# A change to a kernel

A Trainium2 kernel in raw Bass. Each change is traced through the code before it is run; then its result is given, and at the end why.

## The inputs

From the reference program:

~~~python
D_MODEL = 1024
BATCH = 1
SEQ = 512
DEPTH = 1
N_GROUPS = 4
GROUP_WIDTH = D_MODEL // N_GROUPS
HEAD_DIM = 64
GROUP_HEADS = GROUP_WIDTH // HEAD_DIM
CONV_CH = GROUP_WIDTH
CONV_WIDTH = 3
NSA_HEADS = GROUP_HEADS
CMP_LEN = 32
CMP_STRIDE = 16
SLC_LEN = 64
N_SLC = 16
WINDOW = 512
CMP_HIDDEN = GROUP_WIDTH
MLA_HEADS = GROUP_HEADS
Q_LORA = 3 * GROUP_WIDTH // 4
KV_LORA = GROUP_WIDTH // 2
NOPE_DIM = HEAD_DIM
ROPE_DIM = HEAD_DIM // 2
V_DIM = HEAD_DIM
ROPE_THETA = 10000.0
SB_HEADS = GROUP_HEADS
N_BUCKETS = 32
MAX_DISTANCE = 128
D_FF = 4 * D_MODEL
Q_BLOCK = 128
EPS = 1e-6
A_SIZES = [CONV_CH] * 3
NSA_SIZES = [NSA_HEADS * HEAD_DIM] + [HEAD_DIM] * 6 + [3 * NSA_HEADS]
MLA_SIZES = [Q_LORA, KV_LORA, ROPE_DIM]
SB_SIZES = [SB_HEADS * HEAD_DIM] * 3
IN_SIZES = A_SIZES + NSA_SIZES + MLA_SIZES + SB_SIZES
IN_COLS = sum(IN_SIZES)
f32 = jnp.float32
RET_HEADS = 4
RET_DK = 128
RET_DV = 256
RET_CHUNK = 128
GLA_HEADS = 4
GLA_DK = 128
GLA_DV = 256
GLA_RANK = 16
def setup_inputs(seed=0):
    out = dict(first_inputs(seed))
    for name, value in second_inputs(seed + 1).items():
        if name != "x":
            out[name + "_2"] = value
    return out
def setup_inputs(seed=0):
    import zlib
    import numpy as np
    out = dict(_drawn_inputs(seed))
    spreads = {}
    factors = {'conv_b': 3.803,
     'nsa_q_norm': 7.627,
     'nsa_k_norm': 7.966,
     'mla_q_a_norm': 5.567,
     'mla_kv_norm': 3.912,
     'mla_q_norm': 6.123,
     'mla_k_norm': 5.59,
     'norm2_w': 2.71,
     'ret_norm_w_2': 28.0,
     'ret_norm_b_2': 64.0,
     'gla_b_alpha_2': 13.322,
     'gla_norm_w_2': 27.656,
     'attn_sinks_2': 45.512,
     'rel_bias': 3.444,
     'out_norm_w': 3.502,
     'norm_mix_pre_2': 4.314,
     'norm_mix_post_2': 8.0,
     'norm_ffn_pre_2': 7.184,
     'norm_ffn_post_2': 8.0}
    for name, (base, spread) in spreads.items():
        noise = np.random.default_rng([zlib.crc32(name.encode()), seed]).standard_normal(out[name].shape)
        drawn = base * np.exp(spread * noise) if base else spread * noise
        out[name] = __import__('jax').numpy.asarray(drawn.astype(out[name].dtype))
    for name, factor in factors.items():
        out[name] = (out[name] * factor).astype(out[name].dtype)
    return out
~~~

## The kernel

This version passes the check below. Parts that the changes do not touch are left out, as marked.

~~~python
from contextlib import ExitStack
import numpy as np
import concourse.bass as bass
from concourse import mybir
ALU = mybir.AluOpType
ACT = mybir.ActivationFunctionType
F32 = mybir.dt.float32
F32R = mybir.dt.float32r
AX = mybir.AxisListType.X
P = 128
T = 512
NT = T // P
D = 1024
KD = D // P
# ... lines 15 to 19 left out
NH = 4
# ... lines 21 to 29 left out
RAW = 3
SPL = 3
# ... lines 32 to 45 left out
def plan():
# ... lines 47 to 52 left out
    def together(names, src="h"):
        first = len(order)
# ... lines 55 to 111 left out
    part, ends = together(("kvc", "ksw"))
# ... lines 113 to 131 left out
    first = attention([halves(kind, pair, qt) for pair in range(2) for qt in range(NT) for kind in ("slc", "win")])
# ... lines 133 to 158 left out
    part, ends = together([("wout", c) for c in range(3)])
# ... lines 160 to 164 left out
    part, ends = together([("up1", 0, 0)])
# ... lines 166 to 193 left out
    part, ends = together([("rq", 0)])
# ... lines 195 to 231 left out
    for c in range(KD - 1):
        run([F(("wout2", c), "m"), ("sq", "post", c)])
    fm(("wout2", KD - 1), "m")
    order[-1] = ("out_end", ("wout2", KD - 1))
    run([("sq", "post", KD - 1), ("norm", "post"), ("res_half", "post", 0, 0), ("res_half", "post", 1, 0),
         ("u_half", "fpre", 0, 0), ("norm_right", "post"), ("u_half", "fpre", 1, 0),
         ("res_half", "post", 0, 1), ("res_half", "post", 1, 1), ("u_half", "fpre", 0, 1), ("u_half", "fpre", 1, 1),
         ("residual", "post", 2)])
    for c in range(2, KD):
        run([("residual", "post", c + 1)] * (c + 1 < KD) + [("u", "fpre", c)])
    first, kept, late, freed = ("fg", 0, 0), ("fg", 0, 1), ("fu", 0, 1), ("fu", 0, 0)
# ... lines 243 to 252 stand in the diff
            fm(("fg", half, c))
            fm(("fu", half, c))
        down(("down2", half), HALF2, "fpost")
    order.append(("norm", "fpost"))
    order.append(("last_add", "fpost"))
    return order, slots
# ... lines 259 to 269 stand in the diff
IN_PIECES = range(SLOTS["cqr"][0], SLOTS[("fu", 0, 1)][0] + 1)
HALVED = {name for step in ORDER if step[0] == "fmk" and step[-1] == "left" for name in step[1]}
LAST_USE = {}
for n, step in enumerate(ORDER):
    if step[0] in ("tm", "cmp_up") or step[0] == "fm" and step[1] not in TOGETHER:
        LAST_USE[SLOTS[step[1]][0]] = n
    elif step[0] == "fmk" and step[4] == KD:
        for name in step[1]:
            LAST_USE[SLOTS[name][0]] = n
# ... lines 279 to 285 stand in the diff
UNNORMED = ("n1", "n2", "pre_u", "fpre")
FROM_U = (("rq", 0), ("rk", 0), ("rq", 1))
FIRST_LOADS = 2
U_WEIGHT = {"n1": "norm1", "n2": "norm2", "pre_u": "pre", "fpre": "fpre"}
SEMAPHORES = """x_in0 x_in1 x_in2 x_in3 x_back ones_set r_cols mask_in mixer_in kv_in ksw_in kr_in kr_again mla_w zeros table_out sq_pe const_in wqb_in misc_in late_in alibi_in alibi_s bias_in y_out
# ... lines 291 to 297 stand in the diff
        self.at = {}
        self.n = {}
        self.sem = {}
    def did(self, name, *key, by=1):
        self.n[name] = self.n.get(name, 0) + by
        assert (name, key) not in self.at, (name, key)
        self.at[(name, key)] = self.n[name]
        return self.sem[name], by
    def after(self, name, *key):
        v = self.at.get((name, key)) or self.known.get((name, key))
        assert v or not self.known, (name, key)
        return self.sem[name], v or 1
# ... lines 310 to 313 left out
def _program(ctx, nc, a, known):
    C = Counts(known)
    did, after = C.did, C.after
    for name in SEMAPHORES:
        C.sem[name] = ctx.enter_context(nc.semaphore(name))
    for s in range(RAW):
        C.sem[f"w_landed{s}"] = ctx.enter_context(nc.semaphore(f"w_landed{s}"))
    for s in range(NW):
        C.sem[f"u_landed{s}"] = ctx.enter_context(nc.semaphore(f"u_landed{s}"))
    for b in range(8):
        for what in ("bank_full", "bank_free"):
            C.sem[f"{what}{b}"] = ctx.enter_context(nc.semaphore(f"{what}{b}"))
    def sb(name, shape, dt=F32):
        return ctx.enter_context(nc.sbuf_tensor(name, shape, dt))
    bank = [ctx.enter_context(nc.psum_tensor(f"bank{b}", [P, 512], F32)) for b in range(8)]
    x_sb = sb("x_sb", [P, KD, T])
    h_hi, h_lo = sb("h_hi", [P, KD, T], F32R), sb("h_lo", [P, KD, T], F32R)
    w_raw = sb("w_raw", [P, RAW, 1024])
    w_ring = [sb(name, [P, SPL, 1024], F32R) for name in ("w_hi_t", "w_lo_t")]
    par = sb("par", [P, -(-NPCOL // 32) * 32])
    small = sb("small", [P, 4, 8])
# ... lines 335 to 338 left out
    with nc.sbuf_tensor("sq_parts", [P, 3, T], F32R) as sq_r:
# ... lines 340 to 343 left out
    tmp = sb("tmp", [P, 2, T])
# ... lines 345 to 350 left out
    def sa(name, shape, dt=F32):
        return area.enter_context(nc.sbuf_tensor(name, shape, dt))
# ... lines 353 to 366 left out
    part = ExitStack()
    def sp_(name, shape, dt=F32):
        return part.enter_context(nc.sbuf_tensor(name, shape, dt))
# ... lines 370 to 377 left out
    def sm_(name, shape, dt=F32):
        return mla_first.enter_context(nc.sbuf_tensor(name, shape, dt))
# ... lines 380 to 390 left out
    def sn(name, shape, dt=F32):
        return nsa.enter_context(nc.sbuf_tensor(name, shape, dt))
# ... lines 393 to 411 left out
    w_fourth = sp_("w_fourth", [P, 2, 1024], F32R)
# ... lines 413 to 419 left out
    merged = sa("merged_t", [P, KD, T])
    sig = sa("sig", [P, 2, T])
    mixers = ExitStack()
    o_hl = [mixers.enter_context(nc.sbuf_tensor(n, [P, KD, T], F32R)) for n in ("o_hi", "o_lo")]
    inner = ExitStack()
    def si(name, shape, dt=F32):
        return inner.enter_context(nc.sbuf_tensor(name, shape, dt))
# ... lines 427 to 431 left out
    def sg(name, shape, dt=F32):
        return fp.enter_context(nc.sbuf_tensor(name, shape, dt))
# ... lines 434 to 436 left out
    fp.close()
# ... lines 438 to 443 left out
    fp.close()
# ... lines 445 to 447 left out
    inner.close()
    wq = si("wq", [P, 8, T])
    wk = si("wk", [P, 2, T])
    wv = si("wv", [P, NT, 256])
    alibi = si("alibi", [P, 16, 256])
    swa_o = wq
# ... lines 454 to 462 stand in the diff
    sig2, sig_g = si("sig2", [P, 2, T]), si("sig_g", [P, 2, T])
    inner.close()
    area.close()
    last_t = [sig2[:, 0], sig2[:, 1], sig_g[:, 0], sig_g[:, 1]]
    halves_t = [slice(0, T // 2), slice(T // 2, T)]
    last_f = ("down2", 1, KD - 1)
    chunks_of = lambda hi, lo: ([hi[:, c] for c in range(KD)], [lo[:, c] for c in range(KD)])
# ... lines 470 to 476 left out
    def full(name):
        b, k = tenants[name]
        return C.sem[f"bank_full{b}"], k + 1
    def evacuated(name):
        b, k = tenants[name]
        return C.sem[f"bank_free{b}"], k + 1
    def release(name):
        return C.sem[f"bank_free{tenants[name][0]}"], 1
    def ps(name):
        return bank[tenants[name][0]]
# ... lines 487 to 519 left out
    EPS_COL = {"eps": 0, "eps*64": 1, "eps*96": 2, "gn_eps": 3}
# ... lines 521 to 526 left out
    ring_order = [k for k in norm_order if k not in UNNORMED and k[0] != "mq"]
    ring_at = {k: i for i, k in enumerate(ring_order)}
# ... lines 529 to 535 left out
    def rstd(key):
        _, parts, cols, *_ = norms[key]
        if key in UNNORMED:
            return r_h[0:parts, 0:cols]
        return rstd_t[0:(P if key[0] == "mk" else parts), ring_at[key] % 3, 0:cols]
# ... lines 541 to 556 left out
    def att(u):
# ... lines 558 to 571 left out
        if kind == "mla":
            _, h, qt = u
            return dict(q=mq[:, h, qt * P:(qt + 1) * P], k=mk[:, h, 0:(qt + 1) * P], w=(qt + 1) * P,
                        factor=q_factor[:, qt, h:h + 1],
                        bias=causal[:, (NT - 1 - qt) * P:T],
# ... lines 577 to 579 left out
        _, c, hf, qt = u
# ... lines 581 to 603 left out
    SB_OFF = [0, 512, 896, 1152]
# ... lines 605 to 607 left out
    def _(pe):
        filled = list(range(8))
# ... lines 610 to 616 left out
        def fill(name, ins, keep=False):
            b = tenants[name][0]
            ins.then_inc(C.sem[f"bank_full{b}"], 1)
            if not keep:
                filled.append(b)
# ... lines 622 to 627 left out
        def mm(out, lhs, rhs, start, stop, **kw):
            return pe.matmul(out, lhs, rhs, start=start, stop=stop, **kw)
        def mm3(out, wh, wl, xh, xl, start, stop, **kw):
            mm(out, wh, xh, start, False, **kw)
            mm(out, wh, xl, False, False, **kw)
# ... lines 633 to 638 stand in the diff
            else:
                ins.then_inc(*did("slot_used", i))
                slot_done[i] = after("slot_used", i)
        def ms(key, n_src):
            srcs, parts, cols, one, *_ = norms[key]
            if key == "fpost":
                outs = [take(("ms", key, hf))[:, 0:T // 2] for hf in range(2)]
                pe.wait_ge(*after("sq_v", key, KD - 2))
                for hf in range(2):
                    mm(outs[hf], one[:], sq_sum[:, halves_t[hf]], True, False)
                for hf in range(2):
                    pe.wait_ge(*after("sq_s", key, KD - 1, hf))
                    fill(("ms", key, hf), mm(outs[hf], one[:], sq[:, sq_use[(key, KD - 1)] % 2, halves_t[hf]],
                                             False, True))
                return
            out = take(("ms", key))
            if key in IN_PARTS:
# ... lines 656 to 661 stand in the diff
                rhs = sq[0:parts, sq_use[(key, 0)] % 2, 0:cols]
            elif n_src == KD:
                pe.wait_ge(*after("sq_v", key, KD - 2))
                mm(out[:], one[:], sq_sum[:], True, False)
                pe.wait_ge(*after("sq_s", key, KD - 1))
                fill(("ms", key), mm(out[:], one[:], sq[:, sq_use[(key, KD - 1)] % 2], False, True))
                return
            else:
                pe.wait_ge(*after("sq_v", key, n_src - 1))
                rhs = sq_sum[0:parts, 0:cols]
            if key[0] == "mq":
# ... lines 673 to 675 left out
                fill(("ms", key), last)
                return
            rows = P if key[0] == "mk" else parts
            fill(("ms", key), mm(out[0:rows, 0:cols], one[0:parts, 0:rows], rhs, True, True))
# ... lines 680 to 686 left out
        for step in ORDER:
# ... lines 688 to 696 left out
            elif stage == "out_end":
# ... lines 698 to 703 left out
                def rows(hf, k0, k1):
                    side = halves_t[hf]
# ... lines 706 to 737 left out
            elif stage == "fmk":
# ... lines 739 to 744 left out
                if only in (["left"], ["right"]):
                    hf = only == ["right"]
                    side, tail = halves_t[hf], (0,) * (1 - hf)
# ... lines 748 to 802 left out
            elif stage == "tm":
                _, slot, name, cols, s, ns = step
# ... lines 805 to 1060 left out
            elif stage == "gla_turn":
                h = step[1]
                pe.wait_ge(*after("gla_v", "kd", h))
# ... lines 1064 to 1081 left out
            elif stage == "last_add":
# ... lines 1083 to 1085 left out
                for c in range(N_PE):
                    if c + 1 < N_PE:
                        plus_x(c + 1)
                    pe.wait_ge(*after("last_t", c))
# ... lines 1090 to 1106 left out
    def _(act):
        loaded = []
        def functions(which):
            if loaded[-1:] != [which]:
                loaded.append(which)
                if which == "exp_ln":
# ... lines 1113 to 1118 stand in the diff
            C.n["s_chain"] = C.n.get("s_chain", 0) + 1
            act.wait_ge(C.sem["s_chain"], C.n["s_chain"])
        def copy_out(name, dst, src_ap, scale=1.0):
            act.wait_ge(*full(name))
            act.activation(dst, src_ap, ACT.Copy, scale=scale).then_inc(*release(name))
        def ms_full(key):
            return full(("ms", key, 1) if key == "post" else ("ms", key))
# ... lines 1126 to 1133 left out
        def square(key, c):
            srcs, parts, cols, one, scale, eps, waits = norms[key]
# ... lines 1136 to 1138 left out
            if (key, c) == ("fpost", KD - 1):
                act.wait_ge(*full(last_f))
# ... lines 1141 to 1147 left out
            if key == "post":
                act.wait_ge(*full(("wout2", c)))
                src = ps(("wout2", c))[:]
# ... lines 1151 to 1155 left out
        def post_square(hf):
            c = KD - 1
            act.wait_ge(*full(("wout2", c, hf)))
            act.activation(sq[:, sq_use[("post", c)] % 2, halves_t[hf]], ps(("wout2", c, hf))[:, 0:T // 2], ACT.Square)\
               .then_inc(*did("sq_s", "post", c, hf))
        def post_copy(hf):
            c = KD - 1
            act.activation(merged[:, c, halves_t[hf]], ps(("wout2", c, hf))[:, 0:T // 2], ACT.Copy)\
               .then_inc(*release(("wout2", c, hf)))
        def post_rstd(hf):
            r_half = rstd("post")[:, halves_t[hf]]
            act.wait_ge(*full(("ms", "post", hf)))
            act.activation(r_half, ps(("ms", "post", hf))[:, 0:T // 2], ACT.Ln, scale=norms["post"][4],
                           bias=small[:, EPS_COL["eps"], 6:7]).then_inc(*release(("ms", "post", hf)))
            act.wait_ge(*evacuated(("ms", "post", hf)))
            act.activation(r_half, r_half, ACT.Exp, scale=-0.5).then_inc(*did("rstd", "post", hf))
        def norm(key):
            srcs, parts, cols, one, scale, eps, waits = norms[key]
            functions("exp_ln")
            if key == "post":
                sq_free(key, KD - 1)
                post_square(0)
                post_copy(0)
                act.wait_ge(*after("rstd_used", ring_order[ring_at[key] - 3]))
                post_rstd(0)
# ... lines 1181 to 1194 stand in the diff
                factor = q_factor[:, :, key[1]]
                act.activation(factor, ps(("ms", key))[:, 0:NT], ACT.Ln, scale=scale,
                               bias=small[:, EPS_COL[eps], 6:7]).then_inc(*release(("ms", key)))
                act.wait_ge(*evacuated(("ms", key)))
                act.activation(factor, factor, ACT.Exp, scale=-0.5).then_inc(*did("rstd", key))
                return
            rows = P if key[0] == "mk" else parts
            r = ring_at.get(key, 0)
            if r >= 3:
                act.wait_ge(*after("rstd_used", ring_order[r - 3]))
            if key == "n1":
                act.wait_ge(*after("table", "eps"))
            e = EPS_COL[eps]
            act.activation(rstd(key), ps(("ms", key))[0:rows, 0:cols], ACT.Ln, scale=scale,
                           bias=small[0:rows, e, 6:7]).then_inc(*release(("ms", key)))
            act.wait_ge(*evacuated(("ms", key)))
            act.activation(rstd(key), rstd(key), ACT.Exp, scale=-0.5).then_inc(*did("rstd", key))
# ... lines 1212 to 1214 left out
            t = a["table"].tensor
# ... lines 1216 to 1221 left out
        for at, step in enumerate(ORDER):
            stage = step[0]
            for i in HI_AT.get(at, ()):
                n = SPLIT.index(i)
                act.wait_ge(C.sem[f"w_landed{n % RAW}"], 16 * (n // RAW + 1))
                act.wait_ge(*slot_done[BEHIND[i]])
                act.activation(w_hi[RING[i]], w_raw[:, n % RAW], ACT.Copy).then_inc(*did("wa_hi", i))
            if stage == "norm":
                norm(step[1])
            elif stage == "sq_parts":
                key = step[1]
                act.wait_ge(*after("sq_v", key, len(norms[key][0]) - 1))
                act.activation(sum_high(key), sq_sum[:], ACT.Copy).then_inc(*did("sq_hi", key))
            elif stage == "bias_tables":
                for n in range(len(TAB)):
                    act.wait_ge(*evacuated(("tab", n)))
                act.dma_start(a["table"], tab[:]).then_inc(C.sem["table_out"], 16)
# ... lines 1239 to 1241 left out
            elif stage == "apply_h":
                for c in range(KD):
                    act.wait_ge(*(after("rstd_used", step[1]) if c == KD - 1 else after("h_t", step[1], c)))
                    act.activation(h_hi[:, c], tmp[:, c % 2], ACT.Copy).then_inc(*did("h_hi", step[1], c))
            elif stage == "norm_right":
                post_rstd(1)
            elif stage == "u_half":
                _, key, c, hf = step
                side, tail = halves_t[hf], (0,) * (1 - hf)
# ... lines 1251 to 1281 left out
                    t = a["table"].tensor
# ... lines 1283 to 1328 left out
                    act.activation(sig[:, n % 2], ps(name)[:], ACT.Sigmoid).then_inc(*did("gate_s", name))
# ... lines 1330 to 1385 left out
            elif stage == "cmp_up":
# ... lines 1387 to 1391 left out
                act.activation(cmp_t[rows], ps(("cmp_u", kv))[rows, 0:256], ACT.Exp,
                               scale=-1.0).then_inc(*did("cmp_s", kv))
# ... lines 1394 to 1456 left out
            elif stage == "sb_log":
                _, pair, kt = step
                w = T - kt * P
                for h in (2 * pair, 2 * pair + 1):
# ... lines 1461 to 1469 left out
                    act.activation(e, e, ACT.Ln, bias=1.0).then_inc(*did("sb_exp", h, kt))
            elif stage == "sb_exp":
                _, pair, kt = step
                w = T - kt * P
                for h in (2 * pair, 2 * pair + 1):
# ... lines 1475 to 1477 left out
                    act.activation(sb_a[:, h % 2, SB_OFF[kt]:SB_OFF[kt] + w], ps(("r", h, kt))[:, 0:w], ACT.Exp)\
                       .then_inc(*release(("r", h, kt)))
            elif stage == "sb_pv":
                copy_out(("sb_o", step[1]), y[:, 6 + step[1]], ps(("sb_o", step[1]))[:])
            elif stage == "swa_split":
                act.wait_ge(*full(("br", 1, KD - 1)))
                act.wait_ge(*evacuated(("swa_o", KD - 1)))
                for c in range(KD):
                    act.activation(o_hl[0][:, c], swa_o[:, c], ACT.Copy).then_inc(*did("o_hi", c))
            elif stage == "x_again":
                act.wait_ge(*full(("mla_o", 1) if step[1] == 0 else ("r", NH - 1, 0)))
                cc = slice(4 * step[1], 4 * step[1] + 4)
                act.dma_start(x_sb[:, cc], a["x"][:, cc]).then_inc(C.sem["x_back"], 16)
# ... lines 1491 to 1496 left out
            elif stage == "gla_decay":
# ... lines 1498 to 1503 left out
                chain(act.activation(g0, ps(("gz", h))[:], ACT.Abs, bias=col("b_alpha", h)))
                chain(act.activation(g0, g0, ACT.Exp, scale=-1.0))
                act.activation(g0, g0, ACT.Ln, bias=1.0).then_inc(*did("gla_s", "ln", h))
                act.wait_ge(*after("gla_v", "d", h))
                act.activation(g_eb, g_b, ACT.Exp).then_inc(*did("gla_s", "eb", h))
# ... lines 1509 to 1514 stand in the diff
            elif stage == "gla_turn":
                h = step[1]
                if h >= 1:
                    act.wait_ge(*full(("kv", h - 1, NGC - 2)))
                copy_out(("kdt", h), gk_t, ps(("kdt", h))[:].rearrange("p (m k) -> p m k", m=NT))
            elif stage == "gla_chunks":
                h = step[1]
                for e in range(2):
                    if h >= 1:
                        act.wait_ge(*after("gla_done", h - 1, e))
                    copy_out(("gla_o", h, e), mix_o[:, e], ps(("gla_o", h, e))[:])
    @block.vector
    def _(dve):
        def chain(ins):
            ins.then_inc(C.sem["v_chain"], 1)
            C.n["v_chain"] = C.n.get("v_chain", 0) + 1
            dve.wait_ge(C.sem["v_chain"], C.n["v_chain"])
        def own(name, *key):
            dve.wait_ge(*after(name, *key))
        def split(t, hi, lo, *event):
            chain(dve.tensor_copy(hi, t))
            dve.tensor_tensor(lo, t, hi.bitcast(F32), ALU.subtract).then_inc(*did(*event))
            own(*event)
        def squares(key, c):
            srcs, parts, cols, *_ = norms[key]
            if 0 < c < KD - (key not in IN_PARTS):
                own("sq_s", key, c)
                b = [sq[0:parts, sq_use[(key, x)] % 2, 0:cols] for x in (c - 1, c)]
                if c == 1:
                    for k2 in reversed(norm_order[:norm_at[key]]):
                        if len(norms[k2][0]) > 1:
                            dve.wait_ge(*full(("ms", k2, 1) if k2 == "post" else ("ms", k2)))
# ... lines 1547 to 1549 left out
                dve.tensor_tensor(sq_sum[0:parts, 0:cols], b[0] if c == 1 else sq_sum[0:parts, 0:cols], b[1],
                                  ALU.add).then_inc(*did("sq_v", key, c))
        def scaled(key, dst, src, w, parts=P):
            return dve.scalar_tensor_tensor(out=dst, in0=src, scalar=w, in1=rstd(key), op0=ALU.mult, op1=ALU.mult)
        def hidden_low(half, c):
            own("hid_s", ("up1", half, c))
            dve.tensor_tensor(hid1[1][:, c], r1[:, (half * HALF1 + c) % 2], hid1[0][:, c].bitcast(F32), ALU.subtract)\
               .then_inc(*did("hid", "down1", half, c))
            own("hid", "down1", half, c)
        for i, v in enumerate(EPS_VAL):
            ins = dve.memset(small[:, i, 6:7], v)
        ins.then_inc(*did("table", "eps"))
        dve.memset(ones[:], 1.0).then_inc(*did("ones_set"))
        chain(dve.memset(ones64[:], 0.0))
        for g in range(2):
# ... lines 1565 to 1570 stand in the diff
            if stage == "sq_parts":
                key = step[1]
                own("sq_hi", key)
                dve.tensor_tensor(sq_r[:, 2], sq_sum[:], sum_high(key).bitcast(F32), ALU.subtract)\
                   .then_inc(*did("sq_lo", key))
            elif stage == "bias_tables":
                dve.memset(y[:, 5:8], 0.0).then_inc(*did("zeros"))
                for n, (c0, w) in enumerate(TAB):
                    dve.wait_ge(*full(("tab", n)))
                    dve.tensor_copy(tab[:, c0:c0 + w], ps(("tab", n))[0:NH, 0:w]).then_inc(*release(("tab", n)))
            elif stage == "sq":
                squares(*step[1:])
                if step[1] == "post" and step[2] < KD - 1:
                    c = step[2]
                    dve.wait_ge(*full(("wout2", c)))
                    own("sq_s", "post", c)
                    dve.tensor_copy(merged[:, c], ps(("wout2", c))[:]).then_inc(*release(("wout2", c)))
            elif stage == "u_half":
                _, key, c, hf = step
                side, tail = halves_t[hf], (0,) * (1 - hf)
# ... lines 1591 to 1593 left out
                dve.scalar_tensor_tensor(out=u_of[key][1][c][:, side], in0=norms[key][0][c][:, side],
                                         scalar=col(U_WEIGHT[key], c), in1=u_of[key][0][c].bitcast(F32)[:, side],
                                         op0=ALU.mult, op1=ALU.subtract).then_inc(*did("h_ready", key, c, *tail))
            elif stage == "u":
# ... lines 1598 to 1602 left out
                dve.scalar_tensor_tensor(out=u_of[key][1][c], in0=norms[key][0][c], scalar=col(U_WEIGHT[key], c),
                                         in1=u_of[key][0][c].bitcast(F32), op0=ALU.mult, op1=ALU.subtract)\
                   .then_inc(*did("h_ready", key, c))
            elif stage == "r_cols":
                key = step[1]
                dve.wait_ge(*full(("r_cols", key)))
                dve.tensor_copy(r_col[:, 0:NT], ps(("r_cols", key))[:, 0:NT]).then_inc(*release(("r_cols", key)))
            elif stage in ("apply_h", "y_out"):
# ... lines 1611 to 1615 left out
                def normed(c):
# ... lines 1617 to 1620 left out
                    scaled(nk, tmp[:, c % 2], src, w).then_inc(*did(*event))
# ... lines 1622 to 1635 left out
            elif stage == "fm":
# ... lines 1637 to 1664 left out
                elif key in ("ac", "au", "ab"):
# ... lines 1666 to 1668 left out
                    if key == "ac":
                        if c == 0:
                            chain(dve.memset(conv_t, 0.0))
                        ins = dve.tensor_tensor(conv_t[:, 1, 2:2 + T], ps(name)[:], r_h[:], ALU.mult)
                    elif key == "au":
                        ins = dve.tensor_tensor(v, ps(name)[:], conv_t[:, 1, 2:2 + T], ALU.mult)
                    else:
                        own("conv_y", c)
                        ins = dve.tensor_tensor(y[:, c], ps(name)[:], conv_t[:, 1, 2:2 + T], ALU.mult)
# ... lines 1678 to 1705 left out
                elif key == "br":
# ... lines 1707 to 1711 left out
                    ins = dve.tensor_tensor(t, ps(name)[:], sig[:, n % 2], ALU.mult)
# ... lines 1713 to 1765 left out
            elif stage == "cmp_x":
# ... lines 1767 to 1771 left out
                cols = slice(512 * kv, 512 * kv + 512)
                t = cmp_x[:, cols].rearrange("p (j n) -> p j n", n=32)
                chain(dve.memset(cmp_x[:, cols], 0.0))
                for half in range(2):
                    ins = dve.tensor_tensor(t[:, 8 * half:8 * half + 8, 0:N_CMP],
# ... lines 1777 to 1780 left out
            elif stage == "nsa_apply" and step[1] == "ksw":
                own("rstd", "ksw")
                rs = rstd("ksw")
                for dst, p0 in ((kw_d, HD), (ks_d, 0)):
                    ins = dve.scalar_tensor_tensor(out=dst[p0:p0 + HD], in0=ks_d[p0:p0 + HD], scalar=col("nsa_k", 1)[p0:p0 + HD],
# ... lines 1786 to 1943 left out
            elif stage == "sb_soft":
                _, pair, kt = step
                w = T - kt * P
                for h in (2 * pair, 2 * pair + 1):
# ... lines 1948 to 1951 left out
                    sp = sb_sp[:, h % 2, SB_OFF[kt]:SB_OFF[kt] + w]
# ... lines 1953 to 1981 left out
            elif stage in ("ret_out", "gla_out"):
# ... lines 1983 to 1986 left out
                for e in range(2):
# ... lines 1988 to 1995 left out
                    if ret:
                        ins = dve.scalar_tensor_tensor(out=t, in0=t, scalar=col("ret_b", c), in1=silu[:, e],
                                                       op0=ALU.add, op1=ALU.mult)
                    else:
                        ins = dve.tensor_tensor(t, t, silu[:, e], ALU.mult)
# ... lines 2001 to 2009 left out
            elif stage == "gla_split":
                h = step[1]
                if h == 0:
                    dve.wait_ge(*full(("br", 0, KD - 1)))
# ... lines 2014 to 2018 left out
            elif stage == "gla_decay":
# ... lines 2020 to 2023 left out
                dve.tensor_scalar(g_eb, ps(("gz", h))[:], col("b_alpha", h), 0.0, ALU.add, ALU.min)\
                   .then_inc(*release(("gz", h)))
# ... lines 2026 to 2030 left out
                dve.tensor_tensor(g_ed[:].rearrange("p (n c) -> p n c", c=GC),
                                  b4[:, :, GC - 1:GC].to_broadcast([P, NGC, GC]), b4, ALU.subtract)\
                   .then_inc(*did("gla_v", "d", h))
            elif stage == "gla_scale":
# ... lines 2035 to 2044 left out
                dve.tensor_tensor(kf[:, h % 2], kf[:, h % 2], g_ed[:], ALU.mult).then_inc(*did("gla_v", "kd", h))
                own("gla_v", "kd", h)
            elif stage == "gla_turn":
                h = step[1]
                dve.wait_ge(*full(("ga_s", h)))
                dve.tensor_tensor(ga_m, ps(("ga_s", h))[:].rearrange("p (m i) -> p m i", m=NT),
                                  gmask[:, None, :].to_broadcast([P, NT, P]), ALU.mult).then_inc(*release(("ga_s", h)))
            elif stage == "gla_states":
                h = step[1]
                for n in range(NGC - 1):
# ... lines 2055 to 2057 left out
                        ins = dve.tensor_copy(g_st[:, 0], src)
                    else:
                        dve.wait_ge(*evacuated(("kv", h, n - 1)))
                        a_n = g_eb[:, (n + 1) * GC - 1:(n + 1) * GC]
                        ins = dve.scalar_tensor_tensor(out=g_st[:, n], in0=g_st[:, n - 1], scalar=a_n, in1=src,
# ... lines 2063 to 2080 stand in the diff
                        dve.tensor_tensor(x_sb[:, c], x_sb[:, c], t, ALU.add).then_inc(*did("x_ready", "fpost", c))
            elif stage == "res_half":
                _, key, c, hf = step
                side, tail = halves_t[hf], (0,) * (1 - hf)
                own("rstd", key, hf)
                t = tmp[:, c % 2, side]
                chain(dve.scalar_tensor_tensor(out=t, in0=merged[:, c, side], scalar=col(key, c), in1=rstd(key)[:, side],
                                               op0=ALU.mult, op1=ALU.mult))
                dve.tensor_tensor(x_sb[:, c, side], x_sb[:, c, side], t, ALU.add)\
                   .then_inc(*did("x_ready", key, c, *tail))
            elif stage == "residual":
                _, key, c = step
                own("rstd", key, 1)
                if c == KD - 1:
                    for hf in range(2):
                        dve.wait_ge(*evacuated(("wout2", c, hf)))
                if c >= 2:
                    own("x_ready", key, c - 2)
                t = tmp[:, c % 2]
                ins = scaled(key, t, merged[:, c], col(key, c))
                if c == KD - 1:
                    ins.then_inc(*did("rstd_used", key))
# ... lines 2103 to 2105 left out
                dve.tensor_tensor(x_sb[:, c], x_sb[:, c], t, ALU.add).then_inc(*did("x_ready", key, c))
# ... lines 2107 to 2109 left out
    def _(pool):
        def conv(c):
# ... lines 2112 to 2116 left out
            pool.tensor_scalar(yc, v, w[2], col("conv_b", c), ALU.mult, ALU.add).then_inc(*did("p_conv", c, 1))
            for k in (1, 0):
                pool.tensor_scalar(t, conv_t[:, 0, k:k + T], w[k], None, ALU.mult).then_inc(*did("p_conv", c, 2, k))
                pool.wait_ge(*after("p_conv", c, 2, k))
                pool.tensor_tensor(yc, yc, t, ALU.add).then_inc(*did("p_conv", c, 3, k))
                pool.wait_ge(*after("p_conv", c, 3, k))
            pool.tensor_tensor(yc, yc, r_h[:], ALU.mult).then_inc(*did("conv_y", c))
        for n, i in enumerate(SPLIT):
            if i in (SLOTS[("ab", 0)][0] + 2, SLOTS[("ab", 1)][0] + 2):
                conv(1 if i > SLOTS[("ab", 1)][0] else 0)
# ... lines 2127 to 2159 stand in the diff
                            sp.wait_ge(*slot_done[WHOLE[u - NW]])
                        sp.dma_start(u_raw[u % NW], a["w"][i]).then_inc(C.sem[f"u_landed{u % NW}"], 16)
                        continue
# ... lines 2163 to 2168 stand in the diff
                sp.wait_ge(*full(FROM_U[-1]))
                sp.dma_start(decay[:], a["decay"]).then_inc(C.sem["late_in"], 16)
            if name == ("br", 0, 2):
                sp.wait_ge(*after("o_ready", 0, KD - 1))
                sp.wait_ge(C.sem["late_in"], 16)
# ... lines 2174 to 2181 stand in the diff
N_CONST = 1
N_MISC = 2
N_MIXER = 6
N_BIAS = 1 + NH
N_MLA = 3
# ... lines 2187 to 2294 left out
def _params(v):
    f = v["x"].dtype
    cols = lambda w: np.pad(w, (0, -len(w) % P)).reshape(-1, P).T
# ... lines 2298 to 2329 left out
def _program_in(nc, arrays, known):
    a = {k: nc.dram_tensor(f"in_{k}", t.shape, mybir.dt.from_np(t.dtype), kind="ExternalInput").ap()
         for k, t in arrays.items()}
    a["table"] = nc.dram_tensor("table", (NH, 640 + 1024), F32, kind="Internal").ap()
# ... lines 2334 to 2346 left out
~~~

## The check

Each version is built for the chip and then run in the instruction-level simulator with its race detector on. The run must end, and the outputs must be finite and agree with the reference within bounds. A version can fail by a data race, a semaphore race, a deadlock, NaN or inf, wrong values, a read of memory that it has not written, or a refusal by the build. The simulator fills memory that was never written with NaN and refuses most reads of bytes that still belong to an earlier tile. The race detector takes semaphore waits and drains, with what follows from them, as order. Queue order serves between TensorE's matmuls and transposes, except in the row-tile case below; on another engine it does not order a compute instruction's write after an earlier compute instruction's read, whatever the distance. It also counts as data races, when nothing orders them, two engines on one PSUM bank and 32-partition quadrant, reads included; two matmuls from different row tiles of one tiling mode into one bank and quadrant; and two Pool instructions in which different Q7 cores both read or both write the same 16 partitions, the cores being counted from each operand's start partition. A wait on an engine's compute instruction covers its earlier compute instructions. Most reads of SBUF or PSUM bytes last written under another tensor's name are refused, padding included.

## Change 1, to the kernel above

~~~diff
--- before.py
+++ after.py
@@ -243,10 +243,10 @@
     _, ends = together([first, freed, kept, late])
     part, end = together([("fg", 0, 2)])
     third, end_up = together([("fu", 0, 2)])
-    three = (first, freed, kept)
+    four = (first, freed, kept, late)
     run(sqs("fpre", KD) + [("use_h", "fpre")] +
-        [("fmk", three, "h", k, k + 1, side) for side in ("left", "right") for k in range(2)] +
-        [("fmk", (late,), "h", 0, 2), ("fmk", (freed, kept, late, first), "h", 2, KD), part(0, KD), third(0, KD), ("norm", "fpre")] +
+        [("fmk", four, "h", k, k + 1, side) for side in ("left", "right") for k in range(2)] +
+        [("fmk", (freed, kept, late, first), "h", 2, KD), part(0, KD), third(0, KD), ("norm", "fpre")] +
         ends + end + end_up)
     for half in range(2):
         for c in range(3 * (half == 0), HALF2):
@@ -259,11 +259,14 @@
 ORDER, SLOTS = plan()
 N_SLOTS = sum(n for _, n in SLOTS.values())
 WHOLE = [SLOTS[s[1]][0] for s in ORDER if s[0] == "cmp_up"]
-SPLIT = [i for i in range(N_SLOTS) if i not in WHOLE]
-EXTRA, FOURTH = SLOTS[("fg", 0, 0)][0], SLOTS[("wout", 3)][0]
-RINGED = [i for i in SPLIT if i not in (EXTRA, FOURTH)]
+EXTRA, FOURTH, LATE = SLOTS[("fg", 0, 0)][0], SLOTS[("wout", 3)][0], SLOTS[("fu", 0, 1)][0]
+EARLY = {("wout2", 3): EXTRA, ("wout2", 5): LATE}
+SPLIT = [i for i in range(N_SLOTS) if i not in WHOLE and i not in EARLY.values()]
+for name, early in EARLY.items():
+    SPLIT.insert(SPLIT.index(SLOTS[name][0]), early)
+RINGED = [i for i in SPLIT if i not in (EXTRA, FOURTH, LATE)]
 RING = {i: n % SPL for n, i in enumerate(RINGED)}
-RING[EXTRA], RING[FOURTH] = SPL, SPL + 1
+RING[EXTRA], RING[FOURTH], RING[LATE] = SPL, SPL + 1, SPL + 2
 BEHIND = {i: RINGED[n - SPL] for n, i in enumerate(RINGED) if n >= SPL}
 NW = 3
 TOGETHER = {name for step in ORDER if step[0] == "fmk" for name in step[1]}
@@ -279,7 +282,7 @@
     elif step[0] == "down":
         for g in range(step[3] * step[2], (step[3] + 1) * step[2]):
             LAST_USE[SLOTS[step[1]][0] + g // 8] = n
-ACT_HI = [i for i in range(SLOTS[("fg", 0, 5)][0], N_SLOTS)]
+ACT_HI = [i for i in range(SLOTS[("fg", 0, 7)][0], N_SLOTS)]
 HI_AT = {}
 for i in ACT_HI:
     HI_AT.setdefault(LAST_USE[BEHIND[i]], []).append(i)
@@ -291,7 +294,7 @@
 w_hi wa_hi w_lo slot_used v_chain s_chain sq_s sq_v rstd rstd_used ms_lo
 h_t h_hi hy_hi u_hi h_ready x_pool p_chain bias_v bcast_v gate_v nsa_v sq_hi sq_lo cmpx cmp_s cmp_v att_l att_n att_exp att_p att_tr att_done
 lora mla_k mla_q mla_rot sb_sp sb_exp sb_a sb_pe conv_y y_ready p_conv hid_s hid x_ready ret_s ret_a ret_d ret_done sil
-o_ready o_hi m_ready gla_v gla_s gla_kd gla_st gla_a gla_done gla_t prod gate_s merged merged_hl q_s swa_s ft lo_t table last_t last_x""".split()
+o_ready o_hi m_ready gla_v gla_s gla_kd gla_st gla_a gla_done gla_t prod gate_s merged merged_hl q_s swa_s ft lo_t table last_t last_x last_sum last_f first_hi first_lo""".split()
 class Counts:
     def __init__(self, known):
         self.known = known
@@ -454,9 +457,12 @@
     inner.close()
     m_hl = [si("m_hi", [P, KD, T], F32R), si("m_lo", [P, KD, T], F32R)]
     w_extra = si("w_extra", [P, 2, 1024], F32R)
-    w_hi, w_lo = [[t[:, r] for r in range(SPL)] + [w_extra[:, n], w_fourth[:, n]] for n, t in enumerate(w_ring)]
     inner.close()
     mixers.close()
+    mixers.enter_context(nc.sbuf_tensor("up to w_late", [P, KD, T], F32))
+    w_late = mixers.enter_context(nc.sbuf_tensor("w_late", [P, 2, 1024], F32R))
+    mixers.close()
+    w_hi, w_lo = [[t[:, r] for r in range(SPL)] + [w_extra[:, n], w_fourth[:, n], w_late[:, n]] for n, t in enumerate(w_ring)]
     f_acc = merged
     N_PE = 4
     hid2 = [si("hid2_hi", [P, HALF2, T], F32R), si("hid2_lo", [P, HALF2, T], F32R)]
@@ -633,6 +639,8 @@
             return mm(out, wl, xh, False, stop, **kw)
         def slot_ready(i):
             pe.wait_ge(*after("w_lo", i))
+            if i == SPLIT[0]:
+                pe.wait_ge(*after("first_lo"))
         def slot_free(i, ins=None, name=None):
             if name is not None:
                 slot_done[i] = full(name)
@@ -656,6 +664,8 @@
                 pe.wait_ge(*after("sq_lo", key))
                 mm(out[:], ones_r[:], sum_high(key), True, False)
                 fill(("ms", key), mm(out[:], ones_r[:], sq_r[:, 2], False, True))
+                if key == "fpre":
+                    filled.insert(1, filled.pop())
                 return
             if n_src == 1:
                 pe.wait_ge(*after("sq_s", key, 0))
@@ -1113,6 +1123,8 @@
                     act.preload_act_table_set("natural_log_exp_and_others")
         functions("exp_ln")
         act.dma_start(par[:, 0:NPCOL], a["par"]).then_inc(C.sem["const_in"], 16)
+        act.wait_ge(C.sem["w_landed0"], 16)
+        act.activation(w_hi[0][:, 512:1024], w_raw[:, 0, 512:1024], ACT.Copy).then_inc(*did("first_hi"))
         act.wait_ge(C.sem["const_in"], 16 * N_CONST)
         def chain(ins):
             ins.then_inc(C.sem["s_chain"], 1)
@@ -1181,14 +1193,12 @@
                 post_square(1)
                 return
             if key == "fpost":
-                act.wait_ge(*after("rstd_used", ring_order[ring_at[key] - 3]))
                 for hf in range(2):
-                    r_half = rstd(key)[:, halves_t[hf]]
+                    r_half = ps(("ms", key, hf))[:, 0:T // 2]
                     act.wait_ge(*full(("ms", key, hf)))
-                    act.activation(r_half, ps(("ms", key, hf))[:, 0:T // 2], ACT.Ln, scale=scale,
-                                   bias=small[:, EPS_COL[eps], 6:7]).then_inc(*release(("ms", key, hf)))
-                    act.wait_ge(*evacuated(("ms", key, hf)))
-                    act.activation(r_half, r_half, ACT.Exp, scale=-0.5).then_inc(*did("rstd", key, hf))
+                    chain(act.activation(r_half, r_half, ACT.Ln, scale=scale, bias=small[:, EPS_COL[eps], 6:7]))
+                    act.activation(ps(("ms", key, 0))[:, halves_t[hf]], r_half, ACT.Exp, scale=-0.5)\
+                       .then_inc(*did("rstd", key, hf))
                 return
             act.wait_ge(*full(("ms", key)))
             if key[0] == "mq":
@@ -1509,6 +1519,7 @@
                 act.activation(gk_i[:], g_b, ACT.Exp, scale=-1.0).then_inc(*did("gla_s", "enb", h))
                 act.activation(g_ed[:], g_ed[:], ACT.Exp).then_inc(*did("gla_s", "ed", h))
             elif stage == "last_add":
+                act.activation(f_acc[:, KD - 1], ps(last_f)[:], ACT.Copy).then_inc(*did("last_f"))
                 for c in range(N_PE):
                     act.wait_ge(*full(("last", c)))
                     act.activation(x_sb[:, c], ps(("last", c))[:], ACT.Copy).then_inc(*did("last_x", c))
@@ -1565,6 +1576,9 @@
             gs = slice(g * HD, (g + 1) * HD)
             chain(dve.memset(ones64[gs, gs], 1.0))
         dve.memset(rb[N_BUCKETS:N_BUCKETS + 1, :], NEG).then_inc(*did("bcast_v"))
+        dve.wait_ge(*after("first_hi"))
+        dve.tensor_tensor(w_lo[0][:, 512:1024], w_raw[:, 0, 512:1024], w_hi[0].bitcast(F32)[:, 512:1024],
+                          ALU.subtract).then_inc(*did("first_lo"))
         last_h = None
         for step in ORDER:
             stage = step[0]
@@ -2063,18 +2077,20 @@
                                                        op0=ALU.mult, op1=ALU.add)
                     ins.then_inc(*release(("kv", h, n)))
             elif stage == "last_add":
-                r = rstd("fpost")
-                for c in range(KD):
-                    t = last_t[c] if c < N_PE else tmp[:, c % 2]
-                    f = f_acc[:, c] if c < KD - 1 else ps(last_f)[:]
-                    if c >= N_PE + 2:
-                        own("x_ready", "fpost", c - 2)
+                r = ps(("ms", "fpost", 0))[:]
+                for c in (0, 1, 4, 2, 5, 3, 6, 7):
+                    t = last_t[c] if c < N_PE else tmp[:, c % 2] if c < KD - 1 else ps(last_f)[:]
+                    f = f_acc[:, c]
+                    if c == N_PE + 2:
+                        dve.wait_ge(*after("last_sum", c - 2))
+                    if c == KD - 1:
+                        dve.wait_ge(*after("last_f"))
                     for part in halves_t if c == 0 else [slice(0, T)]:
                         if c == 0:
                             own("rstd", "fpost", halves_t.index(part))
                         ins = dve.scalar_tensor_tensor(out=t[:, part], in0=f[:, part], scalar=col("fpost", c),
                                                        in1=r[:, part], op0=ALU.mult, op1=ALU.mult)
-                    if c < N_PE:
+                    if c < KD - 1:
                         ins.then_inc(*did("last_t", c))
                     else:
                         chain(ins)
@@ -2127,33 +2143,42 @@
             pool.wait_ge(C.sem[f"w_landed{n % RAW}"], 16 * (n // RAW + 1))
             if i == EXTRA:
                 pool.wait_ge(*full(("swa_o", KD - 1)))
+            elif i == LATE:
+                pool.wait_ge(*full(("br", 2, KD - 1)))
             elif i == FOURTH:
                 pool.wait_ge(*full(("sc", ("mla", NH - 1, NT - 1))))
             elif i in BEHIND:
                 pool.wait_ge(*slot_done[BEHIND[i]])
+            if i == SLOTS[("fg", 0, 2)][0]:
+                pool.wait_ge(*after("h_ready", "fpre", KD - 1))
             hi, lo, raw = w_hi[RING[i]], w_lo[RING[i]], w_raw[:, n % RAW]
             if i in ACT_HI:
                 pool.wait_ge(*after("wa_hi", i))
             else:
-                pool.tensor_scalar(hi, raw, 1.0, 0.0, ALU.mult, ALU.add).then_inc(*did("w_hi", i))
+                cols = 512 if n == 0 else 1024
+                pool.tensor_scalar(hi[:, 0:cols], raw[:, 0:cols], 1.0, 0.0, ALU.mult, ALU.add).then_inc(*did("w_hi", i))
                 pool.wait_ge(*after("w_hi", i))
-            size = 256 if i in IN_PIECES else 1024
-            for k in range(0, 1024, size):
+            size = 256 if n == 0 or i in IN_PIECES else 1024
+            for k in range(0, cols if n == 0 else 1024, size):
                 piece = slice(k, k + size)
                 ins = pool.tensor_tensor(lo[:, piece], raw[:, piece], hi.bitcast(F32)[:, piece], ALU.subtract)
             ins.then_inc(*did("w_lo", i))
+        for c in range(N_PE, KD - 1):
+            pool.wait_ge(*after("last_t", c))
+            pool.tensor_tensor(x_sb[:, c], x_sb[:, c], tmp[:, c % 2], ALU.add).then_inc(*did("last_sum", c))
     @block.sync
     def _(sp):
-        for i in range(FIRST_LOADS):
-            sp.dma_start(w_raw[:, i], a["w"][i]).then_inc(C.sem[f"w_landed{i}"], 16)
         for g in range(4):
+            if g < FIRST_LOADS:
+                sp.dma_start(w_raw[:, g], a["w"][g]).then_inc(C.sem[f"w_landed{g}"], 16)
             sp.dma_start(x_sb[:, 2 * g:2 * g + 2], a["x"][:, 2 * g:2 * g + 2]).then_inc(C.sem[f"x_in{g}"], 16)
         for step in ORDER:
             stage = step[0]
             name = step[1]
             if stage in ("fm", "tm", "cmp_up", "out_end") or (stage == "down" and step[3] == 0):
                 first, count = SLOTS[name]
-                for i in range(first, first + count):
+                early = [EARLY[name]] if name in EARLY else []
+                for i in early + [i for i in range(first, first + count) if i not in EARLY.values()]:
                     if i in WHOLE:
                         u = WHOLE.index(i)
                         if u >= NW:
@@ -2163,6 +2188,8 @@
                     n = SPLIT.index(i)
                     if n >= RAW:
                         sp.wait_ge(*after("w_lo", SPLIT[n - RAW]))
+                    if n == RAW:
+                        sp.wait_ge(*after("first_lo"))
                     if n >= FIRST_LOADS:
                         sp.dma_start(w_raw[:, n % RAW], a["w"][i]).then_inc(C.sem[f"w_landed{n % RAW}"], 16)
             if name == (("rv", 0), "s", 2):
@@ -2174,8 +2201,9 @@
                 for t, src in ((wa2, "wa2"), (gscan, "gscan"), (gmask, "gmask")):
                     sp.dma_start(t[:], a[src]).then_inc(C.sem["late_in"], 16)
                 sp.wait_ge(C.sem["late_in"], 16 * 4)
-        for c in (0, 4, 1, 5, 2, 3, 6, 7):
-            sp.wait_ge(*(after("last_x", c) if c < N_PE else after("x_ready", "fpost", c)))
+        for c in (0, 1, 4, 5, 2, 3, 6, 7):
+            sp.wait_ge(*(after("last_x", c) if c < N_PE else
+                         after("last_sum", c) if c < KD - 1 else after("x_ready", "fpost", c)))
             sp.dma_start(a["y"][:, c], x_sb[:, c]).then_inc(C.sem["y_out"], 16)
         sp.wait_ge(C.sem["y_out"], 16 * KD)
     return C.at
~~~

### Trace

1. The hunks, in order.
- Plan: `three` becomes `four`, so `late` = ("fu",0,1) joins the left/right `fmk` steps for k = 0, 1.
- Slots: `LATE` and `EARLY` are new, `SPLIT` is reordered, and `RING[LATE]` = 5.
- `ACT_HI` now begins at ("fg",0,7).
- Semaphores last_sum, last_f, first_hi and first_lo are added.
- SBUF: `w_late` is allocated over the closed `mixers` area.
- PE: `slot_ready` also waits first_lo for `SPLIT[0]`, and `filled` is reordered after the fpre `ms`.
- ACT: it copies half of weight 0. The fpost rstd now lives in PSUM. `last_f` is copied into `f_acc`.
- DVE: first_lo is added, and `last_add` has a new chunk order and reads rstd from PSUM.
- Pool: a LATE wait, an h_ready wait, a half-width first split and the last sums are added.
- SP: loads are interleaved, early slots are loaded ahead, and the output order changes.

2. Plan. Does `late` need its bank or weight before either can exist? The four takes run first, freed, kept, late. Formerly three were taken and `late` was the next taken, so the take order is unchanged. The weight waits only on `full(("br", 2, KD - 1))`, which precedes every wout2. The body of `fmk` and the earlier bank tenants are left out; the printed lines show no circular wait.

3. SPLIT against SP. EXTRA sits before the slot of ("wout2",3) and LATE before that of ("wout2",5). SP walks `early + [i ... not in EARLY.values()]`, giving the same sequence at those names, so `n % RAW` agrees on SP, Pool and ACT. `BEHIND` and `RING` both come from the shorter `RINGED`. For ("fg",0,7), the slot three back is ("fu",0,5), an ordinary fm step with a `LAST_USE`.

4. `w_late` bytes. `mixers` held o_hi and o_lo, 8·512·4 = 16384 bytes each. The spacer takes 16384, so `w_late` (2·1024·4 = 8192) covers o_lo chunks 0 to 3. Can Pool overwrite o_lo too early? Its last PE reader is branch 2, and Pool waits for that branch's last fill. m_hl and w_extra begin above o_lo. `hid2` later covers the same place, and `HALF2` is left out. The final fmk order is freed, kept, late, first. If hid2 chunk 0 already overlaps, its writer needs `first` full, and the Trainium skill's TensorE page says matmuls complete in program order, so late's reads are finished. Later chunks come later still.

5. EXTRA is now split earlier. Its wait `full(("swa_o", KD - 1))` is kept, and that fill follows the attention that uses `alibi` in those bytes. The order holds.

6. First split. ACT waits w_landed0 ≥ 16, writes `w_hi[0][:, 512:1024]` and increments first_hi. DVE waits that and writes lo 512:1024. Pool does columns 0:512 in pieces k = 0 and 256. PE waits both w_lo and first_lo. SP's load n = 3 into raw 0 waits `after("first_lo")`, which covers ACT's read as well, so w_landed0 cannot reach 32 while ACT still waits for 16.

7. Reordering `filled`. `fill` appends the ms bank and `insert(1, filled.pop())` moves that same bank to second place. Its next tenant needs ACT's Ln release, which follows from the fill. Pool's new h_ready wait at ("fg",0,2) depends on weights up to wout2, all earlier on Pool, so it closes no cycle.

8. fpost on ACT. For hf = 0, `r_half` is the bank of ms0, call it A, columns 0:256. ACT waits `full(ms0)`, runs Ln in place, passes `chain`, and Exp writes A[0:256] with rstd hf 0. For hf = 1, `r_half` is the bank of ms1, call it B, columns 0:256. Ln is in place in B, then Exp writes `ps(("ms", key, 0))[:, halves_t[hf]]`, that is A[256:512], with rstd hf 1. PE's last fpost write into A comes before full(ms0), and PE afterwards writes B, so PE against ACT is sound.

9. Who else touches A between the two Exps? In DVE's `last_add`, `r = ps(("ms", "fpost", 0))[:]` is bank A. At c = 0 the loop takes `halves_t`. For the first half it does `own("rstd", "fpost", 0)` and then the `scalar_tensor_tensor` with `in1=r[:, part]`, a read of A[0:256] on 128 partitions. Only for the second half does it wait rstd hf 1.

10. Is ACT's second Exp held until that read ends? Before it ACT waits only `full(("ms", key, 1))` and its own s_chain. That fill is a PE matmul after `after("sq_s", key, KD - 1, 1)`, an ACT event. None of these waits names DVE's first product; its event last_t comes only after the second half. DVE's read and ACT's write therefore follow rstd hf 0 with no order between them. The columns are disjoint, but the bank and all four quadrants are shared. The PSUM page says that disjoint columns of one bank and quadrant still collide and must be guarded by bank. In the removed code the halves were written to SBUF `rstd(key)`, where disjoint columns were harmless. This is an unordered bank conflict.

11. The rest of `last_add`. The event order is 0,1,4,2,5,3,6. Chunk 4 uses tmp[0], 5 uses tmp[1], and 6 waits last_sum of 4 before reusing tmp[0]. Pool adds 4, 5, 6, all in SBUF. Chunk 7 reads f_acc[:,7] after last_f and writes the `last_f` bank after ACT's copy. Its only PSUM tensor input is r, and the following add has one too, so the operands are legal. SP waits last_x, last_sum or x_ready as each chunk requires.

12. Weighing. Weights, rings and first loads close on printed waits, and no printed line points to a deadlock or refusal. The fault left is bank A: DVE reading its first half beside ACT's Exp into its second half, unordered on every schedule. The forecast is a data race at the end of the kernel, of the PSUM bank kind.

Verdict before the run: it fails with a data race (chance of passing: 6 in 100).

### Result

The version failed with a data race.

~~~text
PsumBankConflict: PSUM bank conflict (core 0): Activation WRITE(bank3) and the earlier DVE READ(bank3) both use PSUM bank 3, partitions 0-31, and nothing orders them: the earlier instruction is DVE instruction #1373 and engine Activation is only synchronized with DVE instructions through #1372.
Prior Instruction I-15029 : DVE TensorScalarPtr wait:S[rstd]>=33 out=[dt.float32@sig2_set:[[1024, 128], [1, 256]]] in=[dt.float32@merged_t_set:[[4096, 128], [1, 256]], dt.float32@par_set+124:[[160, 128], [1, 1]], dt.float32@bank3_set:[[512, 128], [1, 256]]] op0=AluOpType.mult reverse0=False op1=AluOpType.mult reverse1=False apply_transpose=False is_tensor_scalar_addr=False is_scalar_tensor_tensor=True is_tensor_tensor_scan=False negate_second_output=False 
Current Instruction I-11828 : ACT Activation wait:S[s_chain]>=74 out=[dt.float32@bank3_set+256:[[512, 128], [1, 256]]] in=[dt.float32@bank6_set:[[512, 128], [1, 256]], 0, -0.5, 0] func=ActivationFunctionType.Exp  update:S[rstd]++1
~~~

## Trying a fix

Step 10 found this: bank3 is `ps(("ms", "fpost", 0))`. DVE #1373 reads columns 0:256 after `rstd` 33, while ACT's second Exp writes +256 from bank6 after `s_chain` 74. DVE must wait for the second rstd before its first read; ACT need not then wait for DVE.

~~~diff
--- before.py
+++ after.py
@@ -2088,5 +2088,5 @@
                     for part in halves_t if c == 0 else [slice(0, T)]:
                         if c == 0:
-                            own("rstd", "fpost", halves_t.index(part))
+                            own("rstd", "fpost", 1)
                         ins = dve.scalar_tensor_tensor(out=t[:, part], in0=f[:, part], scalar=col("fpost", c),
                                                        in1=r[:, part], op0=ALU.mult, op1=ALU.mult)
~~~

Every read of `r` now follows ACT's last write to bank 3, and ACT waits for nothing from `last_add` on DVE before that write, so no cycle arises. Counts and space stay unchanged. The stop came before most of `last_add`, so a fault in the Pool sums, the copy of `last_f` or the output order may still be hidden; their printed waits look complete. Chance of passing: 85 in 100.

The patched version passed the check.

The run confirms that one changed wait on DVE, for `rstd` hf 1 in place of hf 0 before the first half of chunk 0, is enough for the whole check; the patched version was not run on a chip. The patch cures the fault, because DVE's first read now follows ACT's last write to that bank. It gives up the overlap of chunk 0's first half with ACT's second half, so the split over `halves_t` there no longer serves a purpose. Exp could instead write SBUF `rstd(key)`, as the removed lines did, with their wait for `rstd_used` and with `r` read from there; that version was not run.

## Why change 1 failed

The deciding rule allows one bank and quadrant to one engine at a time, even on disjoint columns. It is on the Trainium skill's PSUM page and in the check's text. Before the change both halves lay in SBUF `rstd(key)`, where an early read of the first half met no bank rule.

On a chip (not run), accesses that overlap in time raise `PSUM_COLLISION`, status 1004, and the page reports mostly wrong data for colliding readers.

The trace in hindsight. Steps 9 and 10 decided it, and both hold.

Step 2 is false in "The weight waits only on `full(("br", 2, KD - 1))`": Pool first waits `w_landed{n % RAW}` for that slot. Other numbers recount: 16384 and 8192 bytes, four chunks, ring slot 5, pieces 0 and 256.

Steps 2 and 4 rested partly on left-out lines, the `fmk` body and `HALF2`. The failing report names one conflict, so it does not by itself prove the weight slots; the patched version leaves their lines unchanged and passed.

To carry over. When a result built in halves moves from SBUF to one PSUM bank, check that each read of the finished half by another engine is ordered before or after the write of the other half; disjoint columns that were harmless in SBUF collide by bank and quadrant.
